# A change to a kernel

A Trainium2 kernel in raw Bass. Each change is traced through the code before it is run; then its result is given, and at the end why.

## The inputs

From the reference program:

~~~python
D_MODEL = 1024
BATCH = 1
SEQ = 1024
DEPTH = 1
DEC_BATCH = 1
DEC_SEQ = 256
PAST_LEN = 128
D_MIX = D_MODEL
HY_WIDTH = D_MIX // 2
HY_STREAMS = 3
SHORT_CONV = 3
FILT_BANDS = 16
FILT_EMB = 1 + 2 * FILT_BANDS
FILT_HIDDEN = 64
DECAY_TARGET = 1e-2
FAST_DECAY_PCT = 0.3
SLOW_DECAY_PCT = 1.5
N_HEADS = 8
QK_NOPE = 64
QK_ROPE = 32
QK_DIM = QK_NOPE + QK_ROPE
V_DIM = 64
MLA_WIDTH = N_HEADS * V_DIM
Q_LORA = 256
KV_LORA = 128
ROPE_THETA = 10000.0
Q_BLOCK = 128
D_FF = 4 * D_MODEL
PLE_DIM = 256
EPS = 1e-6
IN_COLS = HY_STREAMS * HY_WIDTH + Q_LORA + KV_LORA + QK_ROPE
kernel_name = "hymba_hyena_mla_encoder"
F32 = jnp.float32
~~~

The reference program's inputs, by name, type and shape:

~~~text
x_prompt: float32 [1, 1024, 1024]
x_sample: float32 [1, 256, 1024]
p_prompt: float32 [1, 1, 1024, 256]
p_sample: float32 [1, 1, 256, 256]
attn_norm_w: float32 [1, 1024]
w_in: float32 [1, 1024, 1952]
conv_w: float32 [1, 3, 1536]
conv_b: float32 [1, 1536]
filt_w1: float32 [1, 33, 64]
filt_b1: float32 [1, 64]
filt_freq: float32 [1, 64]
filt_w2: float32 [1, 64, 64]
filt_b2: float32 [1, 64]
filt_w3: float32 [1, 64, 1024]
filt_bias: float32 [1, 512]
q_a_norm_w: float32 [1, 256]
w_q_b: float32 [1, 256, 768]
kv_a_norm_w: float32 [1, 128]
w_kv_b: float32 [1, 128, 1024]
q_norm_w: float32 [1, 96]
k_norm_w: float32 [1, 96]
hy_out_norm_w: float32 [1, 512]
mla_out_norm_w: float32 [1, 512]
w_out: float32 [1, 1024, 1024]
mlp_norm_w: float32 [1, 1024]
w_mlp1: float32 [1, 1024, 4096]
w_mlp2: float32 [1, 4096, 1024]
w_ple_gate: float32 [1, 1024, 1024]
w_ple_proj: float32 [1, 256, 1024]
ple_norm_w: float32 [1, 1024]
~~~

## The kernel

This version passes the check below. Parts that the changes do not touch are left out, as marked.

~~~python
import math
from contextlib import ExitStack
import numpy as np
import concourse.bass as bass
from concourse import mybir
F32 = mybir.dt.float32
F32R = mybir.dt.float32r
ALU = mybir.AluOpType
ACT = mybir.ActivationFunctionType
AX = mybir.AxisListType
P = 128
D = 1024
LP, LS = 1024, 256
T = LP + LS
KD = D // P
HW = 512
CT = HW // P
NH, ROPE, QK = 8, 32, 96
EPS = 1e-6
BANK = 512
TOKENS = [(0, 512), (512, 512), (1024, 256)]
TZ = T + 1
SEG = [(0, 0, LP), (LP + 1, LP, LS)]
B_IN = 0
B_ATT = B_IN + 16
B_OUT = B_ATT + 9
# ... lines 27 to 42 left out
PARAMS = [("attn_norm", 8), ("mlp_norm", 8), ("ple_norm", 8), ("hy_norm", 4), ("mla_norm", 4),
          ("q_a", 2), ("kv_a", 1), ("conv", 48), ("filt_bias", 4), ("q_norm", 1), ("k_norm", 1),
          ("kr_norm", 1), ("filt_b1", 1), ("filt_freq", 1), ("filt_b2", 1), ("eps", 1)]
PCOL, _n = {}, 0
for _name, _w in PARAMS:
# ... lines 48 to 53 stand in the diff
class Steps:
    def __init__(self, eng, sem):
        self.eng, self.sem, self.start, self.count = eng, sem, 0, 0
# ... lines 57 to 61 left out
    def link(self, ins):
        self.did(ins)
        self.settle()
    def enter(self, i, per):
        self.before, self.per = self.start + self.count, per
# ... lines 67 to 70 left out
def build(nc, A, OUT):
    with ExitStack() as ctx:
        def sem(name):
            return ctx.enter_context(nc.semaphore(name))
# ... lines 75 to 77 left out
        def at(name, cols, offset, dt=F32, parts=P):
            assert offset % 32 == 0 and offset + 4 * cols <= SLAB - 32, (name, offset + 4 * cols)
            return nc.alloc_sbuf_tensor_at(name, [parts, cols], dt, offset=BASE + offset)
        TB, GB = 4 * T, 4 * BANK
        PRM, LSUM, NMAX, CON, RING = 0, 384, 704, 736, 1760
        R1 = RING + 6 * 4096
        R2 = R1 + 16 * TB
        ZB = -(-CT * 4 * TZ // 32) * 32
# ... lines 86 to 91 left out
        qms = at("qms", 20, R4 + 8 * TB + 224)
        mhalf = at("mhalf", 10, R4 + 8 * TB + 320)
        root = at("root", 20, R4 + 8 * TB)
        rinv = at("rinv", 20, R4 + 8 * TB + 96)
        gmax = at("gmax", 2, R4 + 8 * TB + 192)
        ones, ident = con[:, 0:P], con[:, P:2 * P]
        wst = [at(f"wst{s}", 1024, RING + 4096 * s) for s in range(2)]
        wh = [at(f"wh{s}", 1024, RING + 4096 * (2 + s), F32R) for s in range(2)]
        wl = [at(f"wl{s}", 1024, RING + 4096 * (4 + s), F32R) for s in range(2)]
        def tok(t, k):
            return t[:, k * T:(k + 1) * T]
        def par(name, k=0):
            return prm[:, PCOL[name] + k:PCOL[name] + k + 1]
        SMALL = R4 + 8 * TB
        msx, epsx, eps2x, epsq, rxi, kvv, kvf = [
            at(n, 10, SMALL + 384 + 64 * k)
            for k, n in enumerate(["msx", "epsx", "eps2x", "epsq", "rxi", "kvv", "kvf"])]
# ... lines 109 to 111 left out
        XL = at("XL", KD * T, R1 + KD * TB, F32R)
        feat = at("feat", T, R3, parts=66)
        farg = at("farg", T, R3 + TB)
# ... lines 115 to 123 stand in the diff
        rx = at("rx", T, R2)
        hraw = at("hraw", TZ + 2, R2 + 5120)
        x1c = at("x1c", TZ, R2 + 10272)
        x0c = at("x0c", CT * TZ, R2)
        zc = at("zc", CT * TZ, R2 + ZB)
# ... lines 129 to 132 left out
        tb = at("tb", 8 * BANK, R2 + ZB)
        tab = [at("tab0", 1024, R2 + 15424), at("tab1", 1024, R2 + ZB + 16384)]
        kfr = [at("kfr0", 3 * BANK, R3 + 2048), at("kfr1", 3 * BANK, R3 + 10240)]
        quad = at("quad", 2 * BANK, R3 + 16384)
        ct = at("ct", 5 * BANK, R2 + 5120)
        yt = at("yt", 4 * T, R2 + ZB)
        latk = at("latk", T, R3 + 2 * TB)
        latr = at("latr", T, R2 + 15392)
        latq = [at("latq0", T, R3), at("latq1", T, R1 + 8 * TB)]
        kvsq = at("kvsq", T, R3)
        kvdiag = at("kvdiag", T, R3 + TB)
        lqsq = [at(f"lqsq{s}", T, R1 + (10 + 2 * s) * TB) for s in range(2)]
        zg = [at(f"zg{k}", T, R1 + (7 + 2 * k) * TB) for k in range(CT)]
        xg = [at(f"xg{k}", T, R4 + [0, 1, 4, 5][k] * TB) for k in range(CT)]
        om = x0c
        kroped, krsq, tabq = [at(n, T, R3 + k * TB) for k, n in enumerate(["kroped", "krsq", "tabq"])]
# ... lines 149 to 171 left out
        vs0 = at("vs0", 10 * 256, R2 + ZB, F32R)
        vs_ = [vs0, vs]
        linv = at("linv", T, R1 + 15 * TB, parts=NH)
        dsq, dss, drc, dt = [at(n, T, R3 + k * TB) for k, n in enumerate(["dsq", "dss", "drc", "dt"])]
        X = at("X", KD * T, R4)
        xhl = at("xhl", 8 * T, R2, F32R)
        xh = [tok(xhl, k) for k in range(4)] + [tok(XH, k) for k in range(4)]
        xl = [tok(xhl, 4 + k) for k in range(4)] + [tok(XL, k) for k in range(4)]
        HH = [tok(XH, 4 + k) for k in range(4)]
        HL = [tok(XL, 4 + k) for k in range(4)]
        rest = at("rest", 16 * T, R1)
        rmix = [at("rhy", T, R2 + 7 * TB), at("rmla", T, R2 + 3 * TB)]
        pp = [tok(rest, 4 + k) for k in range(4)] + [tok(rest, 12 + k) for k in range(4)]
        pst = [drc, dss]
        ps = ctx.enter_context(nc.psum_tensor("ps", [P, 8 * BANK], F32))
        def acc(j):
            s = j % 2 * 3 * BANK
            return ps[:, s:s + T]
        def bank(k, n=BANK):
            return ps[:, k * BANK:k * BANK + n]
        def sub(t, k):
            return t[:, k * P:(k + 1) * P]
        prm_in, filt_in, decay_in = sem("prm_in"), sem("filt_in"), sem("decay_in")
        w_in0, w_in1 = sem("w_in0"), sem("w_in1")
        w_loaded = [w_in0, w_in1]
        w_hi, w_lo = sem("w_hi"), sem("w_lo")
        mm_done, acc_free = sem("mm_done"), sem("acc_free")
        dve_step = sem("dve_step")
        filt_mm, filt_arg, filt_sin, w23_in = sem("filt_mm"), sem("filt_arg"), sem("filt_sin"), sem("w23_in")
        kern_ev, y_ready, spec_mm, spec_ev = sem("kern_ev"), sem("y_ready"), sem("spec_mm"), sem("spec_ev")
        ktab_in = [sem("ktab_in0"), sem("ktab_in1")]
        tab_in = [sem("tab_in0"), sem("tab_in1")]
# ... lines 204 to 212 stand in the diff
            sem(n) for n in ("x_dead", "kv_sq", "kv_mm", "kv_var", "kvf_ready", "kv_sp", "lat_n")]
        lr_ready, lq_sq, lq_mm, epsq_ready = [sem(n) for n in ("lr_ready", "lq_sq", "lq_mm", "epsq_ready")]
        lat_hi, lat_lo, con2_in, ctab_in, gt_ready = [
# ... lines 216 to 220 left out
        qs_mm, qs_ev, rinv_ready, half_ready = [sem(n) for n in ("qs_mm", "qs_ev", "rinv_ready", "half_ready")]
# ... lines 222 to 259 left out
        def _(sp):
# ... lines 261 to 263 left out
            def load_next(b, slot):
                sp.wait_ge(w_lo, b - 1)
                load_block(b, slot)
            def load_att(b):
                sp.wait_ge(w_lo, b - 1)
                sp.dma_start(wst[b % 2][:, 0:BANK], A["wb"][b][:, 0:BANK]).then_inc(w_loaded[b % 2], 16)
# ... lines 270 to 278 left out
            def store_z(c):
                sp.wait_ge(z_mul, c + 1)
                for q, o, n in SEG:
                    sp.dma_start(A["zs"][c][:, o:o + n], zc[:, c * TZ + q:c * TZ + q + n]).then_inc(zs_out, 16)
            def store_x0(c):
                sp.wait_ge(conv_done, 9 + c)
                for q, o, n in SEG:
                    sp.dma_start(A["xs"][c][:, o:o + n], x1c[:, q:q + n]).then_inc(x0_out, 16)
# ... lines 287 to 289 left out
                sp.dma_start(tab[n % 2][:, :], A["tab"][ORDER[n]]).then_inc(tab_in[n % 2], 16)
            def load_kf(n):
                if n >= 2:
# ... lines 293 to 298 stand in the diff
            load_block(B_IN, 0)
            sp.dma_start(con[:, :], A["con"]).then_inc(prm_in, 16)
            for k in range(KD):
# ... lines 302 to 312 stand in the diff
            load_next(B_IN + 5, 1)
            sp.wait_ge(filt_mm, 22)
            load_ktab(0)
            load_ktab(1)
            load_tab(0)
            load_next(B_IN + 6, 0)
            load_next(B_IN + 7, 1)
            load_next(B_IN + 8, 0)
# ... lines 321 to 323 left out
            load_next(B_IN + 9, 1)
# ... lines 325 to 327 left out
            load_next(B_IN + 10, 0)
# ... lines 329 to 334 left out
            load_next(B_IN + 11, 1)
            store_z(3)
            load_next(B_IN + 12, 0)
# ... lines 338 to 375 left out
            for c in range(CT):
                sp.wait_ge(hz_ready, c + 1)
                sp.dma_start(A["hz"][c], tok(yt, c)).then_inc(hz_out, 16)
# ... lines 379 to 381 left out
            for k in range(CT):
                for q, o, n in SEG:
                    sp.dma_start(zc[:, k * TZ + q:k * TZ + q + n], A["hz"][k][:, o:o + n]).then_inc(hz_in[k], 16)
# ... lines 385 to 388 left out
            for k in range(KD):
                sp.dma_start(tok(X, k), tok(A["xT"], k)).then_inc(xr_in[k], 16)
# ... lines 391 to 394 left out
            for k in range(2):
                sp.dma_start(pst[k][:, :], tok(A["pT"], k)).then_inc(pst_in, 16)
# ... lines 397 to 406 left out
        def _(act):
            fn = nc.scalar.activation
            def split(b, free=None, landed=None):
                act.wait_ge(w_loaded[b % 2], 16 * (b // 2 + 1) if landed is None else landed)
                if free is not None:
                    act.wait_ge(*free)
                fn(wh[b % 2][:, :], wst[b % 2][:, :], ACT.Copy).then_inc(w_hi, 1)
            def split_in(i, per, b, free):
                split(b, free, i * (8 * per) + 16 * (b // 2 + 1))
            def split_att(b, free=None):
                act.wait_ge(w_loaded[b % 2], 16 * (b // 2 + 1))
                if free is not None:
                    act.wait_ge(*free)
                fn(wh[b % 2][:, 0:BANK], wst[b % 2][:, 0:BANK], ACT.Copy).then_inc(w_hi, 1)
# ... lines 421 to 433 stand in the diff
                if u == 0 and c:
                    act.wait_ge(z_mul, c)
                if i == 8:
                    act.wait_ge(z_mul, CT)
                if i > 8:
                    act.wait_ge(x0_out, 32 * c)
                fn(conv_out(i), hraw[:, 1:1 + TZ], ACT.Identity, bias=tap(i, 3), scale=tap(i, 1)).then_inc(h_lin, 1)
# ... lines 441 to 448 left out
            def inverse_out(u):
# ... lines 450 to 452 left out
                for h in range(2):
                    ins = fn(kb(YMAP[2 * g + h])[:, 256 * half:256 * half + 256].rearrange("p (c b) -> p c b", c=2),
                             src[:, :, h, :], ACT.Copy)
# ... lines 456 to 479 stand in the diff
            split_at(6)
            middle_tap(4)
            spectrum_out(0)
# ... lines 483 to 512 left out
            fn(kvsq[:, :], acc(J_IN + 12), ACT.Square).then_inc(kv_sq, 1)
            act.wait_ge(acc_free, J_IN + 12)
            fn(latk[:, :], acc(J_IN + 12), ACT.Identity, scale=par("kv_a")).then_inc(acc_free, 1)
# ... lines 516 to 518 left out
            fn(latr[:, :], acc(J_IN + 13), ACT.Copy).then_inc(acc_free, 1)
# ... lines 520 to 523 left out
            fn(tok(LH, 2), latk[:, :], ACT.Copy).then_inc(lat_hi, 1)
            for k in range(2):
                act.wait_ge(mm_done, J_IN + 15 + k)
                act.wait_ge(x_dead, 6)
                fn(tok(LH, k), acc(J_IN + 14 + k), ACT.Identity, scale=par("q_a", k)).then_inc(lat_hi, 1)
                fn(lqsq[k][:, :], acc(J_IN + 14 + k), ACT.Square).then_inc(lq_sq, 1)
                fn(latq[k][:, :], acc(J_IN + 14 + k), ACT.Identity, scale=par("q_a", k)).then_inc(acc_free, 1)
            split_att(B_ATT + 1, (mm_done, J_IN + 16))
            def key_parts(pair):
# ... lines 533 to 535 left out
                fn(ksq[pair][:, :], acc(J_K + pair), ACT.Square).then_inc(k_sq, 1)
# ... lines 537 to 540 left out
                for q, o, n in SEG:
                    ins = fn(om[:, pair * TZ + q:pair * TZ + q + n], acc(J_K + pair)[:, o:o + n], ACT.Identity,
                             scale=par("k_norm"))
                ins.then_inc(acc_free, 1)
            act.wait_ge(lr_ready, 1)
            fn(krsq[:, :], latr[:, :], ACT.Square).then_inc(kr_t, 1)
# ... lines 547 to 549 left out
            fn(kroot[:, :], acc(J_K + 4)[:, 0:80], ACT.Sqrt, bias=par("eps"), scale=1.0 / QK).then_inc(k_rt, 1)
# ... lines 551 to 558 left out
            fn(kinv, acc(J_K + 5)[0:NH, :], ACT.Copy).then_inc(kinv_ready, 1)
# ... lines 560 to 566 left out
            def query_square(j, i):
# ... lines 568 to 571 left out
                fn(qsq[:, o:o + n], bank(7, n), ACT.Square).then_inc(c_sq, 1)
# ... lines 573 to 597 left out
            def exponentials(n):
# ... lines 599 to 605 left out
                fn(ex[n % 2][:, 0:w], ps[:, n % 2 * 1024:n % 2 * 1024 + w], ACT.Exp,
                   bias=nmax[:, n % 2:n % 2 + 1], scale=rinv[:, h % 2 * 10 + t:h % 2 * 10 + t + 1],
                   accum_out=lsum[:, t * NH + h:t * NH + h + 1]).then_inc(s_exp, 1)
# ... lines 609 to 644 left out
            def side_root(q, n):
                act.wait_ge(side_mm, 3 * q + 1)
                fn(root[:, 0:10], bank(6)[:, 0:10], ACT.Sqrt, bias=par("eps"), scale=1.0 / n).then_inc(n_rt, 1)
# ... lines 648 to 670 left out
            def x_part(k, scale=None):
                if scale is None:
                    fn(xh[k], tok(X, k), ACT.Copy).then_inc(n_hi, 1)
                else:
                    fn(xh[k], tok(X, k), ACT.Identity, scale=scale).then_inc(n_hi, 1)
            for m in range(KD):
# ... lines 677 to 686 left out
                fn(dsq[:, :], tok(X, m), ACT.Square).then_inc(n_sq, 1)
# ... lines 688 to 692 left out
            def hidden(j, js, b, f, done, landed):
# ... lines 694 to 700 left out
                fn(dsq[:, :], acc(js + f), ACT.Relu).then_inc(acc_free, 1)
                act.wait_ge(h_v, done + 1)
                fn(HH[f], dt[:, :], ACT.Square).then_inc(h_hi, 1)
# ... lines 704 to 729 left out
            for m in range(KD):
# ... lines 731 to 734 left out
                fn(dsq[:, :], acc(J_PLE + m), ACT.Square).then_inc(pp_sq, 1)
                act.wait_ge(acc_free, J_PLE + m)
                fn(pp[m], acc(J_PLE + m), ACT.Copy).then_inc(acc_free, 1)
                if m in (3, 7):
                    split(B_GATE + m // 4, (mm_done, J_PLE + m + 1))
            for k in range(6, 8):
                x_part(k)
            for m in range(KD):
                j = J_GATE + m
                if m == 0:
                    side_root(3, D)
# ... lines 746 to 751 left out
                fn(dsq[:, :], acc(j), ACT.Sigmoid).then_inc(acc_free, 1)
                if m < 6:
                    split(B_GATE + 2 + m, (mm_done, j + 1))
        @block.gpsimd
        def _(pool):
            G = nc.gpsimd
            def split(b, cols=1024):
# ... lines 759 to 799 stand in the diff
            G.tensor_tensor(tok(LL, 2), latk[:, :], tok(LH, 2).bitcast(F32), ALU.subtract).then_inc(lat_lo, 1)
            for k in range(2):
                pool.wait_ge(acc_free, J_IN + 15 + k)
                pool.wait_ge(lat_hi, k + 2)
                G.tensor_tensor(tok(LL, k), latq[k][:, :], tok(LH, k).bitcast(F32), ALU.subtract).then_inc(lat_lo, 1)
            split(B_ATT + 1, BANK)
            for c in range(CT):
                pool.wait_ge(gt_ready, c + 1)
                pool.wait_ge(xg_in[c], 16)
                G.tensor_tensor(tok(yt, c), tok(yt, c), xg[c][:, :], ALU.mult).then_inc(hz_ready, 1)
                if c == 1:
                    split(B_ATT + 2, BANK)
            def operand_lo(j, i):
# ... lines 813 to 815 left out
                G.tensor_tensor(lo[j % 2][:, o:o + n], cfc[i % 2][:, 0:n], hi[j % 2][:, o:o + n].bitcast(F32),
                                ALU.subtract).then_inc(c_lo, 1)
            for j in range(NH):
# ... lines 819 to 821 left out
                if j == 0:
                    pool.wait_ge(half_ready, 1)
                if j >= 2:
                    pool.wait_ge(s_exp, 10 * (j - 1))
                G.tensor_tensor(rinv[:, j % 2 * 10:j % 2 * 10 + 10], qms[:, j % 2 * 10:j % 2 * 10 + 10],
                                mhalf[:, :], ALU.pow).then_inc(rinv_ready, 1)
# ... lines 828 to 830 left out
        def _(dve):
            V = nc.vector
            st = Steps(dve, dve_step)
            def split(b, slot):
                dve.wait_ge(w_hi, b + 1)
                V.tensor_tensor(wl[slot][:, :], wst[slot][:, :], wh[slot][:, :].bitcast(F32),
                                ALU.subtract).then_inc(w_lo, 1)
            def split_att(b):
                dve.wait_ge(w_hi, b + 1)
                V.tensor_tensor(wl[b % 2][:, 0:BANK], wst[b % 2][:, 0:BANK], wh[b % 2][:, 0:BANK].bitcast(F32),
                                ALU.subtract).then_inc(w_lo, 1)
            def diagonal(d, col=0):
                st.settle()
                st.link(V.reciprocal(rinv[:, col:col + 10], root[:, col:col + 10]))
                for t in range(10):
                    scale(sub(d, t), ident, rinv[:, col + t:col + t + 1])
                tell(diag_ready)
            def tell(s):
                st.settle()
                dve.sem_inc(s, 1)
            def tt(o, a, b, op):
                st.did(V.tensor_tensor(o, a, b, op))
            def axpy(o, c, a, b, op=ALU.add):
                st.did(V.scalar_tensor_tensor(o, a, c, b, ALU.mult, op))
            def scale(o, a, c):
                st.did(V.tensor_scalar(o, a, c, None, ALU.mult))
            def tiles(t, k):
                return t[:, k * BANK:(k + 1) * BANK]
            V.memset(mhalf[:, :], -0.5).then_inc(half_ready, 1)
# ... lines 860 to 868 stand in the diff
                dve.wait_ge(x_hi, k + 1)
# ... lines 870 to 885 stand in the diff
                dve.wait_ge(filt_mm, t + 3)
                V.tensor_tensor(kb(t), bank(6 + t % 2), kb(t), ALU.mult).then_inc(kern_ev, 1)
            def normed(i):
                dve.wait_ge(mm_done, J_IN + i + 1)
                if i:
                    dve.wait_ge(conv_done, i)
                for c, o, n in SEG:
                    tt(hraw[:, 1 + c:1 + c + n], acc(J_IN + i)[:, o:o + n], rx[:, o:o + n], ALU.mult)
                tell(acc_free)
            def left_tap(i):
                dve.wait_ge(h_lin, i + 1)
                st.link(V.scalar_tensor_tensor(conv_out(i), hraw[:, 0:TZ], tap(i, 0), conv_out(i), ALU.mult, ALU.add))
            def right_tap(i):
                V.scalar_tensor_tensor(conv_out(i), hraw[:, 2:2 + TZ], tap(i, 2), conv_out(i), ALU.mult, ALU.add
# ... lines 900 to 907 stand in the diff
                st.settle()
                tt(kb(12, 16), lo, hi, S_)
                st.settle()
# ... lines 911 to 918 left out
            def even_end(a, b):
# ... lines 920 to 927 left out
                tell(y_ready)
# ... lines 929 to 952 left out
            def odd_real(d0, t):
# ... lines 954 to 969 left out
                tell(y_ready)
# ... lines 971 to 979 left out
            def kernel_sample():
# ... lines 981 to 983 left out
                st.settle()
                tt(kb(18), t_(ta, 4), t_(ta, 5), A)
                tt(kb(19), t_(ta, 4), t_(ta, 5), S_)
# ... lines 987 to 1017 stand in the diff
            def spread_out(dst, factor):
                tt(dst[:, :].rearrange("p (t j) -> p t j", t=10), ident.unsqueeze(1).broadcast_to([P, 10, P]),
                   factor[:, :].unsqueeze(2).broadcast_to([P, 10, P]), ALU.mult)
                tell(diag_ready)
            dve.wait_ge(rxi_ready, 1)
            spread_out(xdiag, rxi)
            dve.wait_ge(rx_sp, 1)
            st.did(V.tensor_copy(rx[:, 0:1024], ps[:, 6 * BANK:8 * BANK]))
            tell(rx_taken)
            dve.wait_ge(rx_sp, 2)
# ... lines 1028 to 1033 stand in the diff
            kernel_tile(2)
            right_tap(0)
# ... lines 1036 to 1050 stand in the diff
            right_tap(2)
            folded()
            conv(3)
            kernel_sample()
# ... lines 1055 to 1070 left out
            st.did(V.tensor_copy(kb(16, 18), t_(zT, 8, 10)))
            tt(kb(18), t_(zT, 8), t_(zT, 9), A)
            tt(kb(19), t_(zT, 8), t_(zT, 9), S_)
# ... lines 1074 to 1084 stand in the diff
                g = ORDER[n]
                dve.wait_ge(kf_in[n % 2], 32 * (n // 2 + 1))
                dve.wait_ge(zf_mm, u + 1)
                z = bank(6 + u % 2).rearrange("p (h c) -> p h c", h=2)
                k = kfr[n % 2][:, :].rearrange("p (h c) -> p h c", h=3)
                cols = slice(256 * half, 256 * half + 256)
                q = [quad[:, 256 * m:256 * m + 256] for m in range(4)]
                tt(quad[:, 0:BANK].rearrange("p (h c) -> p h c", h=2), z, k[:, 0:2, cols], ALU.mult)
                tt(quad[:, BANK:2 * BANK].rearrange("p (h c) -> p h c", h=2), z, k[:, 1:3, cols], ALU.mult)
                pr, pi = kb(YMAP[2 * g])[:, cols], kb(YMAP[2 * g + 1])[:, cols]
                st.settle(but=1)
                tt(pr, q[0], q[1], S_)
                st.settle(but=1)
                tt(pi, q[2], q[3], A)
                if g < 2:
                    st.settle()
                    st.did(V.tensor_copy(pr[0:1, :], q[0][0:1, :]))
                    st.did(V.tensor_copy(pi[0:1, :], q[1][0:1, :]))
                tell(p_ready)
# ... lines 1104 to 1183 left out
            def outputs():
# ... lines 1185 to 1195 left out
                tt(out_tile(9), cb(R_(6)), cb(w[19]), S_)
                tell(hy_done)
            product(0)
            product(1)
            left_tap(10)
            right_tap(10)
# ... lines 1202 to 1207 stand in the diff
            product(12)
            product(13)
            right_tap(11)
            product(14)
            product(15)
            even_sums()
            product(16)
            product(17)
            even_folds()
# ... lines 1217 to 1222 stand in the diff
            tell(kv_var)
# ... lines 1224 to 1229 stand in the diff
            outputs()
            dve.wait_ge(kv_sp, 2)
            V.tensor_tensor(latk[:, 1024:T], latk[:, 1024:T], bank(6, 256), ALU.mult).then_inc(lat_n, 1)
            dve.wait_ge(lr_ready, 1)
            dve.wait_ge(ctab_in, 32)
            V.scalar_tensor_tensor(crot[:, :], latr[:, :], par("kr_norm"), ctab[:, :], ALU.mult, ALU.mult
                                   ).then_inc(kr_t, 1)
            for k in range(CT):
                dve.wait_ge(zg_in[k], 16)
                axpy(tok(yt, k), par("filt_bias", k), zg[k][:, :], tok(yt, k))
                tell(gt_ready)
            dve.wait_ge(lq_mm, 1)
            V.scalar_tensor_tensor(epsq[:, :], bank(6, 10), EPS / 256, eps2x[:, :], ALU.mult, ALU.add
                                   ).then_inc(epsq_ready, 1)
            dve.wait_ge(lat_lo, 3)
            scale(tabq[:, :], ctab2[:, :], par("q_norm"))
            dve.wait_ge(kr_u, 1)
            V.tensor_tensor(kroped[64:96, :], crot[64:96, :], cshift[64:96, :], ALU.add).then_inc(kr_s, 1)
# ... lines 1248 to 1254 left out
            def query(j, i):
# ... lines 1256 to 1259 left out
                V.tensor_tensor(cfc[i % 2][:, 0:n], bank(7, n), tabq[:, o:o + n], ALU.mult).then_inc(c_f, 1)
            def query_sums(j):
                dve.wait_ge(qs_mm, j + 1)
                V.scalar_tensor_tensor(qms[:, j % 2 * 10:j % 2 * 10 + 10], bank(7, 10), 1.0 / QK, epsq[:, :],
                                       ALU.mult, ALU.add).then_inc(qs_ev, 1)
            def key(j, i):
# ... lines 1266 to 1273 left out
                V.tensor_tensor(dst[64:128, 0:n], kroped[64:128, o:o + n], ps[64:128, 7 * BANK:7 * BANK + n],
                                ALU.mult).then_inc(c_f, 1)
            def value_lo(p, i):
# ... lines 1277 to 1279 left out
                V.tensor_tensor(v5[:, ta:tb, :, 1, :], bank(7, n).rearrange("p (t h c) -> p t h c", t=tb - ta, h=2),
                                v5[:, ta:tb, :, 0, :].bitcast(F32), ALU.subtract).then_inc(v_lo, 1)
# ... lines 1282 to 1295 left out
            def output(g):
# ... lines 1297 to 1299 left out
                V.tensor_tensor(om[64 * (h % 2):64 * (h % 2) + 64, c:c + 256],
                                bank(6, 256)[0:64, :], oc[:, :], ALU.add).then_inc(o_ev, 1)
# ... lines 1302 to 1318 left out
            for n in range(80):
                h, t, g, u = n // 10, n % 10, n // 2, n % 2
                for k, kt, kn_ in halves(n):
                    dve.wait_ge(t_hi, k + 1)
                    q = (slice(None), slice(kt, kt + kn_), slice(u * P, (u + 1) * P))
                    V.tensor_tensor(ptl[g % 2][:, :].rearrange("p (k q) -> p k q", k=8)[q],
                                    bank(4 + k % 2, kn_ * P).rearrange("p (k q) -> p k q", k=kn_),
                                    pth[g % 2][:, :].rearrange("p (k q) -> p k q", k=8)[q].bitcast(F32),
                                    ALU.subtract).then_inc(t_lo, 1)
# ... lines 1328 to 1356 left out
            def mixer_add(n, src):
# ... lines 1358 to 1360 left out
                V.tensor_tensor(dss[:, :], dss[:, :], src[:, :], ALU.add).then_inc(mix_add, 1)
# ... lines 1362 to 1368 left out
            def residual(m, half, product=dt):
                j = W_OUT[half][m]
                dve.wait_ge(mm_done, j + 1)
                V.tensor_tensor(product[:, 0:T], acc(j), rmix[half][:, :], ALU.mult).then_inc(acc_free, 1)
                dve.wait_ge(acc_free, j + 1)
                V.tensor_tensor(tok(X, m), tok(X, m), product[:, 0:T], ALU.add).then_inc(res_ready, 1)
# ... lines 1375 to 1410 left out
            def x_part(k, scale=None):
                n = KD + X_ORDER.index(k) + 1 if scale is not None else 2 * KD + k + 1
                dve.wait_ge(n_hi, n)
                if scale is None:
                    V.tensor_tensor(xl[k], tok(X, k), xh[k].bitcast(F32), ALU.subtract).then_inc(n_lo, 1)
# ... lines 1416 to 1418 left out
            def add_square(m, ready):
# ... lines 1420 to 1422 left out
                else:
                    dve.wait_ge(n_sum, m)
                    V.tensor_tensor(dss[:, :], dss[:, :], dsq[:, :], ALU.add).then_inc(n_sum, 1)
# ... lines 1426 to 1446 left out
            def hidden(j, b, slot, f, done):
                dve.wait_ge(acc_free, j + (f + 1))
                V.tensor_tensor(dt[:, :], dsq[:, :], dss[:, :], ALU.mult).then_inc(h_v, 1)
# ... lines 1450 to 1452 left out
                V.tensor_tensor(HL[f], drc[:, :], HH[f].bitcast(F32), ALU.subtract).then_inc(h_lo, 1)
                split(b, slot)
                dve.wait_ge(h_lo, done + 1)
            def output_tile(j, js, m):
                dve.wait_ge(mm_done, j + (m + 1))
                V.tensor_tensor(tok(X, m), tok(X, m), acc(js + m), ALU.add).then_inc(acc_free, 1)
# ... lines 1459 to 1498 left out
            for m in range(KD):
# ... lines 1500 to 1504 left out
                V.tensor_tensor(dt[:, :], dt[:, :], dsq[:, :], ALU.mult).then_inc(sig_used, 1)
                dve.wait_ge(sig_used, m + 1)
                V.tensor_tensor(tok(X, m), tok(X, m), dt[:, :], ALU.add).then_inc(y_done, 1)
# ... lines 1508 to 1510 left out
        def _(pe):
            mm = nc.tensor.matmul
            def passes(out, terms, first=True, last=True):
                n = len(terms)
                for k, ((ah, al), (bh, bl)) in enumerate(terms):
                    mm(out, ah, bh, start=first and k == 0, stop=False)
                    mm(out, ah, bl, start=False, stop=False)
                    ins = mm(out, al, bh, start=False, stop=last and k == n - 1)
                return ins
            def weights_ready(b):
                pe.wait_ge(w_lo, b + 1)
# ... lines 1522 to 1524 left out
            def linear(j, jslot, slot, subs, xs, waits=(), first=True, last=True, aside={}, dead=None):
                if first:
                    slot_ready(j)
                for k, (s, (xh, xl)) in enumerate(zip(subs, xs)):
                    if waits:
                        pe.wait_ge(*waits[k])
                    for a, b in ((wh, xh), (wh, xl), (wl, xh)):
                        for o, n in TOKENS:
                            ins = mm(acc(jslot)[:, o:o + n], sub(a[slot], s), b[:, o:o + n],
                                     start=(first and k == 0 and a is wh and b is xh),
                                     stop=(last and k == len(subs) - 1 and a is wl))
# ... lines 1536 to 1538 left out
                        ins.then_inc(dead, 1)
                    for step in aside.get(k, ()):
                        step()
# ... lines 1542 to 1560 stand in the diff
                else:
                    for n in range(2):
                        ins = mm(bank(6 + n), ones, d[:, n * BANK:(n + 1) * BANK], start=True, stop=True)
                ins.then_inc(done, 1)
            def x_spread(piece):
                if piece:
                    pe.wait_ge(rx_taken, 1)
                else:
                    pe.wait_ge(diag_ready, 1)
                spread_rows(xdiag, piece, rx_sp)
            def kernel_tile(t):
                back, half = t >= 8 and t < 16 or t >= 18, t // 10
                if t >= 2:
                    pe.wait_ge(kern_ev, t - 1)
# ... lines 1575 to 1580 stand in the diff
            def kernel_group(n):
                g = ORDER[n]
                pe.wait_ge(ktab_in[n % 2], 16 * (n // 2 + 1))
# ... lines 1584 to 1586 left out
                for h in range(2):
                    for k in range(2):
                        ins = mm(bank(6 + h), sub(ktab[n % 2], 2 * h + k), kb(YMAP[2 * g + k]),
                                 start=(k == 0), stop=(k == 1))
                ins.then_inc(spec_mm, 1)
            def z_turn(t):
                col = t * P + (t >= 8)
                if t == 0:
                    pe.wait_ge(z_mul, CT)
# ... lines 1596 to 1598 left out
                for c in range(CT):
                    ins = nc.tensor.transpose(bank(6 + t % 2)[:, c * P:(c + 1) * P],
                                              zc[:, c * TZ + col:c * TZ + col + P], ident)
# ... lines 1602 to 1614 left out
            def z_inverse(u):
# ... lines 1616 to 1618 left out
                for c in range(2):
                    for h in range(2):
                        o = 256 * half + P * c
                        ins = mm(bank(6 + u % 2)[:, 256 * c:256 * c + 256], kb(YMAP[2 * g + h])[:, o:o + P],
# ... lines 1623 to 1631 left out
            def kv_sums():
                pe.wait_ge(kv_sq, 1)
                pe.wait_ge(inv_ev, 20)
                for t in range(10):
                    ins = mm(bank(6)[:, t:t + 1], sub(kvsq, t), ones[:, 0:1], start=True, stop=True)
# ... lines 1637 to 1641 left out
                    pe.wait_ge(diag_ready, 2)
                spread_rows(kvdiag, piece, kv_sp)
            xs = [(tok(XH, k), tok(XL, k)) for k in range(KD)]
# ... lines 1645 to 1662 stand in the diff
                if k == 7:
                    kernel_tile(0)
            def two_tiles(k):
                kernel_tile(2 * k + 1)
                kernel_tile(2 * k + 2)
            def last_tiles(k):
                if k < 3:
                    kernel_tile(17 + k)
# ... lines 1671 to 1679 left out
            def turns(k):
                for t in {4: (0, 1, 2), 5: (3, 4, 5), 6: (6, 7), 7: (8, 9)}.get(k, ()):
                    z_turn(t)
# ... lines 1683 to 1974 left out
    return feat, np.ascontiguousarray(decay, dtype=np.float32)
# ... lines 1976 to 2023 left out
def parameters(p):
# ... lines 2025 to 2036 left out
    put("k_norm", np.concatenate([k[:64], k[:64]])[:, None])
    kr = np.concatenate([k[64:], k[64:][SWAP]])
    put("kr_norm", np.concatenate([kr, kr])[:, None])
    for name, src in (("filt_b1", "filt_b1"), ("filt_freq", "filt_freq"), ("filt_b2", "filt_b2")):
        put(name, np.concatenate([p[src], p[src]])[:, None])
    out[:, PCOL["eps"]] = EPS
    return out
def twice(w):
    out = np.zeros((2 * w.shape[0], 2 * w.shape[1]), np.float32)
    out[:w.shape[0], :w.shape[1]] = out[w.shape[0]:, w.shape[1]:] = w
    return out
def feature_major(a, b):
    x = np.concatenate([a, b], 0).T
    return np.ascontiguousarray(x.reshape(-1, P, T).transpose(1, 0, 2).reshape(P, -1))
def kernel(**inputs):
# ... lines 2052 to 2054 left out
    one = {k: v[0] for k, v in p.items()}
    feat, decay = filter_constants()
    tabq, tabk = rotary_tables()
    con, con2 = selections()
    arrays = {
        "xT": feature_major(one["x_prompt"], one["x_sample"]),
# ... lines 2061 to 2066 stand in the diff
        "w3": np.concatenate([one["filt_w3"], one["filt_w3"]]), "tab": fft_tables(),
    }
    nc = bacc.Bacc("TRN2", target_bir_lowering=False, num_devices=1)
    aps = {k: nc.dram_tensor(k, v.shape, F32, kind="ExternalInput").ap()
# ... lines 2071 to 2077 left out
    y = np.asarray(y).reshape(P, KD, T).transpose(2, 1, 0).reshape(T, D)
    return np.ascontiguousarray(y[:LP])[None], np.ascontiguousarray(y[LP:])[None]
~~~

## The check

Each version is built for the chip and then run in the instruction-level simulator with its race detector on. The run must end, and the outputs must be finite and agree with the reference within bounds. A version can fail by a data race, a semaphore race, a deadlock, NaN or inf, wrong values, a read of memory that it has not written, or a refusal by the build. The simulator fills memory that was never written with NaN and refuses most reads of bytes that still belong to an earlier tile. The race detector takes semaphore waits and drains, with what follows from them, as order. Queue order serves between TensorE's matmuls and transposes, except in the row-tile case below; on another engine it does not order a compute instruction's write after an earlier compute instruction's read, whatever the distance. It also counts as data races, when nothing orders them, two engines on one PSUM bank and 32-partition quadrant, reads included; two matmuls from different row tiles of one tiling mode into one bank and quadrant; and two Pool instructions in which different Q7 cores both read or both write the same 16 partitions, the cores being counted from each operand's start partition. A wait on an engine's compute instruction covers its earlier compute instructions. Most reads of SBUF or PSUM bytes last written under another tensor's name are refused, padding included.

## Change 1, to the kernel above

~~~diff
--- before.py
+++ after.py
@@ -48,6 +48,7 @@
     PCOL[_name] = _n
     _n += _w
 NPARAM = _n
+TURN = float(np.nextafter(np.float32(2 * math.pi), np.float32(0)))
 GROUPS = 10
 ORDER = [1, 9, 0, 5, 3, 7, 2, 8, 4, 6]
 YMAP = [2, 3, 18, 19, 8, 12, 0, 1, 10, 14, 4, 5, 11, 15, 6, 7, 9, 13, 16, 17]
@@ -115,9 +116,10 @@
         frnd = at("frnd", T, R3 + 2 * TB)
         fhid = at("fhid", T, R3 + 3 * TB)
         xraw = at("xraw", KD * T, R4)
-        xsq = [at(f"xsq{s}", T, R2 + ZB + s * TB) for s in range(2)]
-        xss = at("xss", T, R2 + ZB + 2 * TB)
-        xdiag = xsq[0]
+        xt = [at("xt0", D, R2 + ZB + TB), at("xt1", D, R2 + ZB + TB + 4096), at("xt2", D, R2 + 15424)]
+        xdiag = at("xdiag", T, R2 + ZB)
+        xsum = at("xsum", 10, R2 + ZB + 13312)
+        fturn = at("fturn", 3, R2 + ZB + 13376)
         fw1 = at("fw1", P, R2 + ZB + 15360, parts=66)
         fw2 = at("fw2", P, R2 + ZB + 15872)
         fw3 = at("fw3", 1024, R2 + ZB + 16384)
@@ -204,9 +206,11 @@
         kf_in = [sem("kf_in0"), sem("kf_in1")]
         kst_out, zs_out, x0_out = sem("kst_out"), sem("zs_out"), sem("x0_out")
         x_in = [sem(f"x_in{k}") for k in range(KD)]
-        x_sq, x_sum, x_hi, x_lo = sem("x_sq"), sem("x_sum"), sem("x_hi"), sem("x_lo")
-        rx_mm, ms_ready, rxi_ready, rx_sp, rx_taken = [
-            sem(n) for n in ("rx_mm", "ms_ready", "rxi_ready", "rx_sp", "rx_taken")]
+        x_hi, x_lo, x_sum = sem("x_hi"), sem("x_lo"), sem("x_sum")
+        xt_in = [sem(f"xt_in{s}") for s in range(3)]
+        ms_ready, rxi_ready, rx_sp, rx_taken = [
+            sem(n) for n in ("ms_ready", "rxi_ready", "rx_sp", "rx_taken")]
+        turn_ready, filt_lin = sem("turn_ready"), sem("filt_lin")
         h_lin, conv_done, z_mul, zt_mm, zt_ev = [sem(n) for n in ("h_lin", "conv_done", "z_mul", "zt_mm", "zt_ev")]
         zf_mm, p_ready, inv_mm, inv_ev, hy_done = [sem(n) for n in ("zf_mm", "p_ready", "inv_mm", "inv_ev", "hy_done")]
         x_dead, kv_sq, kv_mm, kv_var, kvf_ready, kv_sp, lat_n = [
@@ -293,6 +297,10 @@
                     sp.wait_ge(p_ready, 2 * n - 2)
                 sp.dma_start(kfr[n % 2][:, 0:1024], A["kf"][ORDER[n]]).then_inc(kf_in[n % 2], 16)
                 sp.dma_start(kfr[n % 2][:, 1024:1536], A["kf"][ORDER[n]][:, 0:BANK]).then_inc(kf_in[n % 2], 16)
+            def load_tokens(t):
+                if t >= 3:
+                    sp.wait_ge(x_sum, t - 2)
+                sp.dma_start(xt[t % 3][:, :], A["xt"][t]).then_inc(xt_in[t % 3], 16)
             sp.dma_start(feat[:, :], A["feat"]).then_inc(filt_in, 16)
             sp.dma_start(fw1[:, :], A["w1"]).then_inc(filt_in, 16)
             sp.dma_start(prm[:, :], A["prm"]).then_inc(prm_in, 16)
@@ -302,11 +310,14 @@
                 sp.dma_start(tok(xraw, k), tok(A["xT"], k)).then_inc(x_in[k], 16)
             sp.dma_start(fw2[:, :], A["w2"]).then_inc(w23_in, 16)
             load_block(B_IN + 1, 1)
+            for t in range(3):
+                load_tokens(t)
             sp.dma_start(fw3[:, :], A["w3"]).then_inc(w23_in, 16)
+            for t in range(3, 10):
+                load_tokens(t)
             load_next(B_IN + 2, 0)
             load_next(B_IN + 3, 1)
             sp.wait_ge(x_lo, KD)
-            sp.wait_ge(x_sq, KD)
             for q in range(4):
                 sp.dma_start(kb(5 * q, 5 * q + 5), A["decay"][:, 5 * q * BANK:5 * (q + 1) * BANK]).then_inc(decay_in, 16)
             load_next(B_IN + 4, 0)
@@ -421,13 +432,18 @@
             def x_hi_part(k):
                 act.wait_ge(x_in[k], 16)
                 fn(tok(XH, k), tok(xraw, k), ACT.Identity, scale=par("attn_norm", k)).then_inc(x_hi, 1)
-            def x_square(k):
-                if k >= 2:
-                    act.wait_ge(x_sum, max(1, k - 2))
-                fn(xsq[k % 2][:, :], tok(xraw, k), ACT.Square).then_inc(x_sq, 1)
+            def token_sums(t):
+                act.wait_ge(xt_in[t % 3], 16 * (t // 3 + 1))
+                fn(xt[t % 3][:, :], xt[t % 3][:, :], ACT.Square, accum_out=xsum[:, t:t + 1]).then_inc(x_sum, 1)
+            def filter_turns(layer):
+                act.wait_ge(filt_mm, layer + 1)
+                if layer == 0:
+                    act.wait_ge(turn_ready, 1)
+                fn(farg[:, :], acc(1), ACT.Identity, bias=fturn[:, 1 + layer:2 + layer], scale=fturn[:, 0:1]
+                   ).then_inc(filt_lin, 1)
             def filter_sine(layer):
                 act.wait_ge(filt_arg, layer + 1)
-                fn(fhid[:, :], farg[:, :], ACT.Sin).then_inc(filt_sin, 1)
+                fn(fhid[:, :], frnd[:, :], ACT.Sin, scale=-TURN).then_inc(filt_sin, 1)
             def middle_tap(i):
                 act.wait_ge(acc_free, J_IN + i + 1)
                 c, u = part(i)
@@ -456,24 +472,27 @@
                 ins.then_inc(inv_ev, 1)
             def split_at(i):
                 split(B_IN + i, (mm_done, J_IN + i - 1))
+            act.wait_ge(half_ready, 1)
+            fn(gmax[:, 0:1], mhalf[:, 0:1], ACT.Sin)
+            split(B_IN)
             act.wait_ge(prm_in, 32)
-            split(B_IN)
-            for k in range(3):
+            x_hi_part(0)
+            x_hi_part(1)
+            filter_turns(0)
+            for k in range(2, 5):
                 x_hi_part(k)
-            x_square(0)
-            x_hi_part(3)
-            x_square(1)
-            x_hi_part(4)
             filter_sine(0)
             x_hi_part(5)
-            x_square(2)
+            split(B_IN + 1)
             x_hi_part(6)
-            x_square(3)
+            token_sums(0)
+            filter_turns(1)
             x_hi_part(7)
-            split(B_IN + 1)
-            for k in range(4, KD):
-                x_square(k)
+            for t in range(1, 5):
+                token_sums(t)
             filter_sine(1)
+            for t in range(5, 10):
+                token_sums(t)
             for i in range(1, 5):
                 split_at(i + 1)
                 middle_tap(i - 1)
@@ -759,41 +778,14 @@
                 pool.wait_ge(w_hi, b + 1)
                 G.tensor_tensor(wl[b % 2][:, 0:cols], wst[b % 2][:, 0:cols], wh[b % 2][:, 0:cols].bitcast(F32),
                                 ALU.subtract).then_inc(w_lo, 1)
-            def square_sum(k):
-                pool.wait_ge(x_sq, k + 1)
-                if k > 1:
-                    pool.wait_ge(x_sum, k - 1)
-                a = xsq[0] if k == 1 else xss
-                G.tensor_tensor(xss[:, :], a[:, :], xsq[k % 2][:, :], ALU.add).then_inc(x_sum, 1)
-            def gate_z(c):
-                pool.wait_ge(conv_done, 2 * c + 2)
-                z = zc[:, c * TZ:(c + 1) * TZ]
-                G.tensor_tensor(z, z, x1c[:, :], ALU.mult).then_inc(z_mul, 1)
-            for k in range(1, KD):
-                square_sum(k)
             pool.wait_ge(half_ready, 1)
             pool.wait_ge(ms_ready, 1)
             G.tensor_tensor(rxi[:, :], msx[:, :], mhalf[:, :], ALU.pow).then_inc(rxi_ready, 1)
-            pool.wait_ge(w_lo, 2)
-            split(B_IN + 2)
-            split(B_IN + 3)
-            gate_z(0)
-            split(B_IN + 4)
-            split(B_IN + 5)
-            gate_z(1)
-            split(B_IN + 6)
-            split(B_IN + 7)
-            gate_z(2)
-            split(B_IN + 8)
-            split(B_IN + 9)
-            gate_z(3)
-            for b in range(B_IN + 10, B_IN + 15):
-                split(b)
             pool.wait_ge(kv_var, 1)
             G.tensor_tensor(kvf[:, :], kvv[:, :], mhalf[:, :], ALU.pow).then_inc(kvf_ready, 1)
-            split(B_IN + 15)
             pool.wait_ge(acc_free, J_IN + 14)
             G.tensor_tensor(latr[:, :], latr[:, :], rx[:, :], ALU.mult).then_inc(lr_ready, 1)
+            pool.wait_ge(w_lo, B_ATT)
             split(B_ATT, BANK)
             pool.wait_ge(lat_hi, 1)
             pool.wait_ge(x_dead, 6)
@@ -860,9 +852,6 @@
             for col in (0, LP + 1, TZ + 1):
                 st.did(V.memset(hraw[:, col:col + 1], 0.0))
             ROUND = 1.5 * 2.0 ** 23
-            C1 = 6.28125
-            C2 = float(np.float32(2 * math.pi - C1))
-            PI = float(np.nextafter(np.float32(math.pi), np.float32(0)))
             C = [1.0, math.cos(math.pi / 8), math.cos(math.pi / 4), math.cos(3 * math.pi / 8)]
             A, S_ = ALU.add, ALU.subtract
             def x_low(k):
@@ -870,16 +859,19 @@
                 V.scalar_tensor_tensor(tok(XL, k), tok(xraw, k), par("attn_norm", k), tok(XH, k).bitcast(F32),
                                        ALU.mult, ALU.subtract).then_inc(x_lo, 1)
             def argument(layer):
-                dve.wait_ge(filt_mm, layer + 1)
-                st.link(V.tensor_scalar(farg[:, :], acc(1), par("filt_b1" if layer == 0 else "filt_b2"),
-                                        par("filt_freq"), ALU.add, ALU.mult))
-            def turns():
-                st.link(V.tensor_scalar(frnd[:, :], farg[:, :], 1 / (2 * math.pi), ROUND, ALU.mult, ALU.add))
-                st.link(V.tensor_scalar(frnd[:, :], frnd[:, :], ROUND, None, ALU.subtract))
-            def reduced(c):
-                st.link(V.scalar_tensor_tensor(farg[:, :], frnd[:, :], -c, farg[:, :], ALU.mult, ALU.add))
-            def bounded():
-                V.tensor_scalar(farg[:, :], farg[:, :], PI, -PI, ALU.min, ALU.max).then_inc(filt_arg, 1)
+                dve.wait_ge(filt_lin, layer + 1)
+                if layer:
+                    dve.wait_ge(filt_sin, 1)
+                st.link(V.tensor_scalar(frnd[:, :], farg[:, :], ROUND, None, ALU.add))
+                V.scalar_tensor_tensor(frnd[:, :], frnd[:, :], ROUND, farg[:, :], ALU.subtract, ALU.subtract
+                                       ).then_inc(filt_arg, 1)
+            def gate_z(c):
+                dve.wait_ge(conv_done, 2 * c + 2)
+                z = zc[:, c * TZ:(c + 1) * TZ]
+                V.tensor_tensor(z, z, x1c[:, :], ALU.mult).then_inc(z_mul, 1)
+            def lows(i):
+                if i >= 2:
+                    split(B_IN + i, i % 2)
             def kernel_tile(t):
                 if t % 5 == 0:
                     dve.wait_ge(decay_in, 16 * 4)
@@ -900,8 +892,11 @@
                                        ).then_inc(conv_done, 1)
             def conv(i):
                 normed(i)
+                lows(i + 2)
                 left_tap(i)
                 right_tap(i)
+                if i in (3, 5, 7):
+                    gate_z(i // 2)
             def t_(t, n, m=None):
                 return t[:, n * BANK:(n + 1 if m is None else m) * BANK]
             def even_start(lo, hi):
@@ -987,31 +982,23 @@
                 tell(y_ready)
             def kernel_odd(a):
                 return t_(ta, a) if a < 4 else kb(4 + a)
-            dve.wait_ge(w_hi, 1)
-            V.tensor_tensor(wl[0][:, :], wst[0][:, :], wh[0][:, :].bitcast(F32), ALU.subtract).then_inc(w_lo, 1)
             dve.wait_ge(prm_in, 32)
+            st.link(V.tensor_scalar(fturn[:, 0:1], par("filt_freq"), 1 / (2 * math.pi), None, ALU.mult))
+            tt(fturn[:, 1:2], fturn[:, 0:1], par("filt_b1"), ALU.mult)
+            tt(fturn[:, 2:3], fturn[:, 0:1], par("filt_b2"), ALU.mult)
+            tell(turn_ready)
+            split(B_IN, 0)
             x_low(0)
             x_low(1)
             argument(0)
-            x_low(2)
-            turns()
-            x_low(3)
-            reduced(C1)
-            x_low(4)
-            reduced(C2)
-            bounded()
-            x_low(5)
+            for k in range(2, 6):
+                x_low(k)
+            split(B_IN + 1, 1)
             x_low(6)
             x_low(7)
-            dve.wait_ge(w_hi, 2)
-            V.tensor_tensor(wl[1][:, :], wst[1][:, :], wh[1][:, :].bitcast(F32), ALU.subtract).then_inc(w_lo, 1)
             argument(1)
-            turns()
-            reduced(C1)
-            reduced(C2)
-            bounded()
-            dve.wait_ge(rx_mm, 1)
-            st.link(V.tensor_scalar(msx[:, :], bank(6, 10), 1.0 / D, EPS, ALU.mult, ALU.add))
+            dve.wait_ge(x_sum, 10)
+            st.link(V.tensor_scalar(msx[:, :], xsum[:, :], 1.0 / D, EPS, ALU.mult, ALU.add))
             dve.sem_inc(ms_ready, 1)
             st.did(V.tensor_scalar(epsx[:, :], msx[:, :], EPS, None, ALU.mult))
             st.did(V.tensor_scalar(eps2x[:, :], msx[:, :], EPS * EPS, None, ALU.mult))
@@ -1028,6 +1015,7 @@
             st.did(V.tensor_copy(rx[:, 1024:T], bank(6, 256)))
             tell(rx_taken)
             normed(0)
+            lows(2)
             kernel_tile(0)
             left_tap(0)
             kernel_tile(1)
@@ -1036,15 +1024,20 @@
             for t in range(3, 7):
                 kernel_tile(t)
             normed(1)
+            lows(3)
             kernel_tile(7)
             kernel_tile(8)
             left_tap(1)
             kernel_tile(9)
             kernel_tile(10)
             right_tap(1)
-            for t in range(11, 17):
+            kernel_tile(11)
+            kernel_tile(12)
+            gate_z(0)
+            for t in range(13, 17):
                 kernel_tile(t)
             normed(2)
+            lows(4)
             for t in range(17, 20):
                 kernel_tile(t)
             left_tap(2)
@@ -1074,11 +1067,13 @@
             tell(y_ready)
             even_start(t_(zT, 0, 4), t_(zT, 4, 8))
             normed(9)
+            lows(11)
             even_end(t_(tb, 0), t_(tb, 7))
             left_tap(9)
             right_tap(9)
             odd_imag(turned(4), tb)
             normed(10)
+            lows(12)
             odd_real(turned(0), tb)
             def product(u):
                 n, half = u // 2, u % 2
@@ -1202,6 +1197,7 @@
             for u in range(2, 10):
                 product(u)
             normed(11)
+            lows(13)
             product(10)
             product(11)
             left_tap(11)
@@ -1217,6 +1213,7 @@
             product(18)
             product(19)
             even_parts()
+            lows(14)
             odd_sums()
             dve.wait_ge(kv_mm, 1)
             st.did(V.scalar_tensor_tensor(kvv[:, :], bank(6, 10), 1.0 / P, epsx[:, :], ALU.mult, ALU.add))
@@ -1224,6 +1221,7 @@
             odd_folds()
             dve.wait_ge(kvf_ready, 1)
             spread_out(kvdiag, kvf)
+            lows(15)
             odd_parts()
             dve.wait_ge(kv_sp, 1)
             V.tensor_tensor(latk[:, 0:1024], latk[:, 0:1024], ps[:, 6 * BANK:8 * BANK], ALU.mult).then_inc(lat_n, 1)
@@ -1542,19 +1540,13 @@
             def filter_layer(layer):
                 w, x = [(fw1, feat), (fw2, fhid)][layer]
                 if layer:
-                    pe.wait_ge(w23_in, 32)
+                    pe.wait_ge(w23_in, 16)
                     pe.wait_ge(filt_sin, 1)
                 else:
                     pe.wait_ge(filt_in, 32)
                 for o, n in TOKENS:
                     ins = mm(acc(1)[:, o:o + n], w[:, :], x[:, o:o + n], start=True, stop=True)
                 ins.then_inc(filt_mm, 1)
-            def x_sums():
-                pe.wait_ge(x_sum, KD - 1)
-                pe.wait_ge(prm_in, 32)
-                for t in range(10):
-                    ins = mm(bank(6)[:, t:t + 1], sub(xss, t), ones[:, 0:1], start=True, stop=True)
-                ins.then_inc(rx_mm, 1)
             def spread_rows(d, piece, done):
                 if piece:
                     ins = mm(bank(6, LS), ones, d[:, 2 * BANK:T], start=True, stop=True)
@@ -1575,6 +1567,7 @@
                 else:
                     pe.wait_ge(rx_taken, 2)
                     pe.wait_ge(filt_sin, 2)
+                    pe.wait_ge(w23_in, 32)
                 rows = slice(64 * half, 64 * half + 64)
                 mm(bank(6 + t % 2), fhid[rows, (t % 10) * P:(t % 10 + 1) * P],
                    fw3[rows, BANK * back:BANK * back + BANK], start=True, stop=True).then_inc(filt_mm, 1)
@@ -1645,18 +1638,16 @@
             def block(i, aside, waits=(), dead=None):
                 weights_ready(B_IN + i)
                 if i == 1:
-                    pe.wait_ge(filt_arg, 2)
+                    pe.wait_ge(filt_lin, 2)
                 linear(J_IN + i, J_IN + i, (B_IN + i) % 2, range(KD), xs, waits, dead=dead,
                        aside={k: [lambda k=k: aside(k)] for k in range(KD)})
             def nothing(k):
                 pass
             def second_layer(k):
-                if k == 5:
+                if k == 2:
                     filter_layer(1)
             def x_norm(k):
-                if k == 1:
-                    x_sums()
-                if k == 4:
+                if k == 5:
                     x_spread(0)
                 if k == 6:
                     x_spread(1)
@@ -2061,6 +2052,7 @@
         "pT": feature_major(one["p_prompt"][0], one["p_sample"][0]),
         "wb": weight_blocks(one["w_in"], one["w_q_b"], one["w_kv_b"], one["w_out"], one["w_mlp1"],
                             one["w_mlp2"], one["w_ple_gate"], one["w_ple_proj"]),
+        "xt": np.concatenate([one["x_prompt"], one["x_sample"]], 0).reshape(10, P, D),
         "prm": parameters(one), "con": con, "con2": con2, "tabq": tabq, "tabk": tabk,
         "feat": feat, "decay": decay,
         "w1": twice(one["filt_w1"]), "w2": twice(one["filt_w2"]),
~~~

### Trace

1. Hunks in order.
- TURN constant added.
- xt0, xt1, xt2, xdiag, xsum and fturn replace xsq and xss in R2.
- Semaphores: x_sq and rx_mm removed; xt_in[3], turn_ready and filt_lin added.
- SP: `load_tokens`, ten DMAs through three slots; the w3 load now sits between the third and fourth; the x_sq wait is removed.
- ACT: `token_sums`, `filter_turns`, a new `filter_sine`, an early Sin on gmax, a new opening order.
- Pool: square_sum, gate_z and the splits of blocks 2 to 15 removed; a `w_lo` wait on B_ATT added.
- DVE: new `argument`, plus gate_z, `lows` and fturn; msx comes from xsum; lows(2) to lows(15) placed.
- PE: `filter_layer(1)` waits `w23_in` 16 instead of 32 and moves to k == 2; `kernel_tile` gains `w23_in` 32; x_sums removed; x_spread(0) moved to k == 5; block 1 waits `filt_lin` 2.
- Host: array "xt", shape [10, 128, 1024].

2. Addresses. TB = 5120 and ZB = 20512. Relative to R2+ZB: xdiag 0..5120, xt0 5120..9216, xt1 9216..13312, xsum 13312..13352, fturn 13376..13388, fw1 from 15360, fw2 from 15872, fw3 16384..20480. None overlap. xt2 is R2+15424..19520, above x1c (ends 15396) and below ZB. It has the same bytes as tab0. Can `load_tab(0)` overwrite it early? SP first waits `filt_mm` 22, which needs kernel tiles, which need `rx_taken` 2, which descends from `x_sum` 10. Ordered. The later zc writes over xdiag, xt, xsum and fturn are conv outputs fed by `normed`, which DVE issues after the same chain.

3. Token ring. t=0: no wait, slot 0, `xt_in[0]` reaches 16, and `token_sums(0)` waits 16. t=3: SP waits `x_sum` 1, so slot 0 has been read and squared in place; ACT waits 32. t=9: SP waits `x_sum` 7, slot 0, and ACT waits 16*4 = 64. Each slot has its own semaphore with one DMA in flight. DVE reads xsum after `x_sum` 10, and ten columns have been written. The same increment placement serves lsum through `s_exp`. Closed.

4. Sine path. `filter_turns(0)` waits `filt_mm` 1 and `turn_ready` 1, and writes farg = f/(2π)·(a+b), with fturn holding scale and both biases. The fturn writers are DVE instructions after `prm_in` 32, closed by `tell`. `argument(0)` waits `filt_lin` 1 and forms round(u) − u, within ±0.5. Sin uses scale −TURN, giving at most 3.1415925, just under π, with the right sign. Layer 1: farg is rewritten after ACT passed `filt_arg` 1, and frnd after DVE passed `filt_sin` 1. fhid is rewritten after ACT passed `filt_mm` 2. acc(1) is rewritten after PE passed `filt_sin` 1, and block 1 enters it after `filt_lin` 2. All closed. The early Sin reads mhalf after `half_ready` 1.

5. Removed Pool work. Does gate_z stay ordered? `gate_z(0)` waits `conv_done` 2 and comes after right_tap(1) on DVE; middle_tap(2) waits `z_mul` 1, and left_tap(2) comes after the gate. conv(3), conv(5) and conv(7) give gates 1, 2 and 3, so CT = 4 is reached. Splits: DVE does blocks 0 and 1, lows(2) to lows(4), conv(i) giving i+2, then 11 to 15, so w_lo reaches 16 in order. Pool's wait on `B_ATT` = 16 fits.

6. Could a low part deadlock? lows(2) waits `w_hi` 3, and `split_at(2)` waits the end of block 0, not block 1; `normed(0)` already needed that. lows(3) waits the end of block 1, as `normed(1)` does. lows(5) in conv(3) waits `split_at(5)` on mm_done for block 3, which `normed(3)` also needs. lows(14) and lows(15) depend on ACT and PE placement in omitted lines; nothing printed shows a cycle.

7. Decay loads. They overwrite xraw bytes. Is the dropped `x_sq` wait needed? ACT now reads xraw only in `x_hi_part`, whose results DVE awaits before `x_lo`; `x_lo` 8 covers both readers.

8. Filter weights. SP issues:
`sp.dma_start(fw2[:, :], A["w2"]).then_inc(w23_in, 16)`
then block 1, then `load_tokens(0..2)`, then
`sp.dma_start(fw3[:, :], A["w3"]).then_inc(w23_in, 16)`.
In `load_tokens` the only wait is under `if t >= 3`, so the printed lines put no wait between the two. load_block's body is omitted, but it is used without the wait that `load_next` adds before calling it, and block 1 goes into an empty slot.

9. What does `pe.wait_ge(w23_in, 16)` then mean? Before, PE waited 32, the full sum of both transfers. Now 16 can be reached by any mix of w2's and w3's increments. The Trainium skill, page "DMA: Bandwidth & Descriptors", says that a DMA's engines post their increments separately, and that with two DMAs in flight on one semaphore a wait can pass before the first has landed; completion is not FIFO per issuing engine. For instance, 12 increments from w2 and 4 from w3 make 16 while part of fw2 is missing.

10. Does another wait close it? Before reading fw2, PE has `filt_sin` 1 and the block 0 waits. These descend from feat, fw1, prm, x and block 0 loads, none from w2's completion. The three token loads add time but no order. `kernel_tile`'s wait of 32 protects fw3 only, later. The omitted PE lines do not alter the printed `filter_layer` wait. The hazard is met in the first block of matmuls at k == 2.

11. Do other semaphores have this shape? `prm_in` and `filt_in` are waited at 32 for two loads, `decay_in` at 64 for four, and kf_in at 32 per pair. Partial counts elsewhere are split per slot (tab_in, ktab_in, xt_in). x0_out at 32*c is separated, since each store waits a later `conv_done`. `w23_in` at 16 is the only printed wait on a partial count with both DMAs free to run.

12. Weighing. The value path, the overlays, the ring and the moved gates close. The remaining fault is the ambiguous wait on `w23_in`: two unordered DMAs can satisfy it. The missing order exists on every schedule, while stale fw2 data would need an unlucky one. The expected first report is a semaphore race, with a data race on fw2 as its consequence. Doubt remains only over hidden lines.

Verdict before the run: it fails with a semaphore race (chance of passing: 14 in 100).

### Result

The version failed with a semaphore race.

~~~text
SemaphoreRace: PE (I-4768) waits for semaphore $113 w23_in >= 16, which can be met by SP (I-181) (incremented it to 16) and also by SP (I-186) (incremented it to 32): on hardware the wait may pass after either.
~~~

## Trying a fix

Steps 8 to 10 found this fault: SP (I-181) is the `fw2` load, SP (I-186) the `fw3` load, and PE (I-4768) the wait `pe.wait_ge(w23_in, 16)` in `filter_layer(1)`. The repair must order `fw3`'s increments after the sixteen from `fw2`; no other printed wait needs this.

~~~diff
--- before.py
+++ after.py
@@ -313,4 +313,5 @@
             for t in range(3):
                 load_tokens(t)
+            sp.wait_ge(w23_in, 16)
             sp.dma_start(fw3[:, :], A["w3"]).then_inc(w23_in, 16)
             for t in range(3, 10):
~~~

SP now issues the `fw3` load only after all sixteen increments of `fw2`, so PE's wait at 16 can only mean that `fw2` has landed, and `kernel_tile` still waits 32. The `fw2` load is already issued and waits for no engine, so no cycle arises, and no semaphore is added. The first three token loads stay ahead of the wait. The remaining risk is a second race in omitted lines, such as the splits and gates moved from Pool to DVE. Chance of passing: 84 in 100.

The patched version deadlocked.

~~~text
DeadlockException: Deadlock detected!
simulate(): machine quiescent with 7 timeline(s) still parked — deadlock:
  Core 0: SP waits for PL, PL waits for DVE, DVE waits for SP.
  The program has branches, so an instruction said to be still to come may never run.
  Core 0: SP is stuck at I-324 (DMACopy, kernel.py:266): w_lo (Sem106) is 13 and must be >= 14. PL I-2122 (TensorTensor, kernel.py:780) would add 1, but comes 3 instructions after I-2117, where PL is stuck; 53 more instructions would add to it.
  Core 0: PL is stuck at I-2117 (TensorTensor, kernel.py:786): kv_var (Sem160) is 0 and must be >= 1. DVE I-2932 (EventSemaphore, just before kernel.py:845) would add 1, but comes 116 instructions after I-2753, where DVE is stuck.
[cut]
~~~

### A second try, on top of the first

The `w23_in` race is gone; a deadlock that it hid now shows. SP stands at `load_next` with `w_lo` 13 and needs 14, so it is loading block 15 and needs block 13's low part. Change 1 moved that split from Pool to DVE, as `lows(13)`, after products 2 to 9 and `normed(11)`. DVE is at I-2753 and waits for SP, likely for a `kf_in` load that stands behind the block 15 load in left-out lines. Pool only waits for `kv_var`. Before the change Pool split block 13 independently of DVE's products. The late low parts can therefore go to another queue, which does not hold those products. Pool takes 13 to 15 in their old places, since nearby DVE positions rest on left-out lines. It first waits `w_lo` 13, so that its increment plainly comes after that of `lows(12)`.

~~~diff
--- before.py
+++ after.py
@@ -783,6 +783,10 @@
             pool.wait_ge(ms_ready, 1)
             G.tensor_tensor(rxi[:, :], msx[:, :], mhalf[:, :], ALU.pow).then_inc(rxi_ready, 1)
+            pool.wait_ge(w_lo, B_IN + 13)
+            split(B_IN + 13)
+            split(B_IN + 14)
             pool.wait_ge(kv_var, 1)
             G.tensor_tensor(kvf[:, :], kvv[:, :], mhalf[:, :], ALU.pow).then_inc(kvf_ready, 1)
+            split(B_IN + 15)
             pool.wait_ge(acc_free, J_IN + 14)
             G.tensor_tensor(latr[:, :], latr[:, :], rx[:, :], ALU.mult).then_inc(lr_ready, 1)
@@ -1199,5 +1203,4 @@
                 product(u)
             normed(11)
-            lows(13)
             product(10)
             product(11)
@@ -1215,5 +1218,4 @@
             product(19)
             even_parts()
-            lows(14)
             odd_sums()
             dve.wait_ge(kv_mm, 1)
@@ -1223,5 +1225,4 @@
             dve.wait_ge(kvf_ready, 1)
             spread_out(kvdiag, kvf)
-            lows(15)
             odd_parts()
             dve.wait_ge(kv_sp, 1)
~~~

DVE supplies `w_lo` 1 to 13, and Pool, having waited for 13, supplies 14 to 16, so every count has one meaning. Block 13's split now needs `w_hi` 14 but none of DVE's later products, as in the version that passed, which frees SP. Each `wl` slot is still rewritten only behind the `mm_done` wait in `split_at`. DVE keeps the gates and blocks 0 to 12. The main risk is a further fault later in the program, not yet reached by either run. Chance of passing: 83 in 100.

The patched version passed the check.

The run confirms both cures together: the ordered `fw3` load and the handover of low parts at `w_lo` 13; the patched version was not run on a chip. It gives up the overlap of the `fw2` and `fw3` loads, and it takes back three splits that the change moved to DVE. That `kf_in` is what DVE lacked stays a guess at left-out lines. Only block 13 was shown stuck. The first try says that the repair must order `fw3`'s increments; the old wait for 32 or a semaphore for each load would remove that race too. The second try calls block 13's split on Pool independent of DVE's products; that split still waits for `w_hi` 14, and what ACT needs before it gives that count stands in left-out lines.

## Why change 1 failed

The race is settled by one rule: a wait for part of a semaphore's sum identifies a DMA only if the other DMA's increments are ordered after the wait or after the increments that it counts. Before the change PE waited for 32, the sum of both loads, which could only mean that both had landed.

A chip is exposed too. The DMA page of the Trainium skill says that the engines of a DMA post their increments separately, and that with two DMAs in flight on one semaphore a wait can pass before the earlier has fully landed. PE could then multiply by a partly loaded fw2. How often that would happen is not run.

The second fault is a cycle of queues. An in-order queue holds everything behind a wait, so work that frees another queue may not stand behind work that needs that queue's later output. Before the change Pool held the late splits, so they did not stand behind DVE's products in its queue. Which SP load closed the cycle rests on left-out lines.

The trace in hindsight. The verdict was right. Steps 8 to 10 decided it: no wait between the two loads, 16 reachable by a mix of increments, and no other wait of PE descending from the fw2 load.

Step 11 holds. `act.wait_ge(prm_in, 32)` and `dve.wait_ge(prm_in, 32)` are full sums. ACT's `act.wait_ge(x0_out, 32 * c)` is partial, but its later stores are not free to run, because `store_x0(c)` first waits for `conv_done` 9 + c. Step 7's count of 8 and step 3's 64 recount correctly.

Step 6 asked the right question but named `lows(14)` and `lows(15)` as the ones that rest on left-out lines and passed over `lows(13)`, which stands behind products 0 to 9 and `normed(11)` in DVE's queue. The deadlock lay there. The patched version moves all three back to Pool. It keeps the printed filter values, the token ring and the gates on DVE.

To carry over. When a change lowers a wait on a semaphore that several DMAs increment, check whether the other DMA's increments are ordered after that wait or after the increments that it counts; if neither holds, the full sum, an added order or a semaphore per DMA identifies the transfer. When it moves work to another engine's queue, check also that nothing ahead of it there needs a load, or other work, that stands behind its own result.
